# A change to a kernel

A Trainium2 kernel in raw Bass for eight cores. Each change is traced through the code before it is run; then its result is given, and at the end why.

## The inputs

From the reference program:

~~~python
D_MODEL = 1024
BATCH = 1
SEQ = 512
DEPTH = 2
CHUNK = 128
D_SGU = D_MODEL
SGU_GROUPS = 8
SGU_GC = D_SGU // SGU_GROUPS
D_POOL = D_MODEL
POOL_WINDOWS = (2, 4, 8, 16)
POOL_GROUPS = len(POOL_WINDOWS)
POOL_GC = D_POOL // POOL_GROUPS
D_CONV = D_MODEL
CONV_WIDTH = 31
N_BRANCH = 3
D_FF = -(-8 * D_MODEL // (3 * 256)) * 256
EPS = 1e-6
OFF_U = 0
OFF_V = OFF_U + D_SGU
OFF_POOL = OFF_V + D_SGU
OFF_GLU = OFF_POOL + D_POOL
OFF_GATE = OFF_GLU + 2 * D_CONV
D_IN = OFF_GATE + N_BRANCH * D_MODEL
kernel_name = "hybrid_sgu_pool_conv_adaln_block"
_drawn_inputs = setup_inputs
def setup_inputs(seed: int = 0) -> dict:
    key = jax.random.key(seed)
    ks = jax.random.split(key, 32)
    L, D = DEPTH, D_MODEL
    def nrm(k, shape, scale):
        return jax.random.normal(k, shape, dtype=jnp.float32) * scale
    return {
        "x": nrm(ks[0], (BATCH, SEQ, D), 1.0),
        "c": nrm(ks[1], (BATCH, D), 1.0),
        "w_ada": nrm(ks[2], (L, D, 6 * D), 0.5 * D ** -0.5),
        "b_ada": nrm(ks[3], (L, 6 * D), 0.01),
        "g_mix": 1.0 + nrm(ks[4], (L, D), 0.1),
        "w_in": nrm(ks[5], (L, D, D_IN), D ** -0.5),
        "b_in": nrm(ks[6], (L, D_IN), 0.01),
        "sgu_ln_g": 1.0 + nrm(ks[7], (L, D_SGU), 0.1),
        "sgu_ln_b": nrm(ks[8], (L, D_SGU), 0.01),
        "sgu_w_s": nrm(ks[9], (L, SGU_GROUPS, CHUNK, CHUNK), 0.5 * CHUNK ** -0.5),
        "sgu_b_s": 1.0 + nrm(ks[10], (L, SGU_GROUPS, CHUNK), 0.1),
        "w_pa": nrm(ks[11], (L, D_SGU, D), D_SGU ** -0.5),
        "pool_w": nrm(ks[12], (L, POOL_GROUPS, POOL_GC, POOL_GC), POOL_GC ** -0.5),
        "pool_scale": 1.0 + nrm(ks[13], (L, D_POOL), 0.1),
        "w_pb": nrm(ks[14], (L, D_POOL, D), D_POOL ** -0.5),
        "conv_w": nrm(ks[15], (L, CONV_WIDTH, D_CONV), CONV_WIDTH ** -0.5),
        "conv_b": nrm(ks[16], (L, D_CONV), 0.01),
        "conv_ln_g": 1.0 + nrm(ks[17], (L, D_CONV), 0.1),
        "conv_ln_b": nrm(ks[18], (L, D_CONV), 0.01),
        "w_pc": nrm(ks[19], (L, D_CONV, D), D_CONV ** -0.5),
        "w_out": nrm(ks[20], (L, D, D), D ** -0.5),
        "g_ffn": 1.0 + nrm(ks[21], (L, D), 0.1),
        "w_ffn_in": nrm(ks[22], (L, D, 2 * D_FF), D ** -0.5),
        "w_ffn_out": nrm(ks[23], (L, D_FF, D), D_FF ** -0.5),
        "g_final": 1.0 + nrm(ks[24], (D,), 0.1),
    }
def setup_inputs(seed=0):
    import zlib
    import numpy as np
    out = dict(_drawn_inputs(seed))
    spreads = {}
    factors = {'b_ada': 3.554,
     'b_in': 8.0,
     'sgu_ln_g': 8.0,
     'sgu_ln_b': 64.0,
     'sgu_b_s': 3.361,
     'conv_b': 8.0,
     'conv_ln_g': 3.247,
     'conv_ln_b': 42.214,
     'pool_scale': 3.109}
    for name, (base, spread) in spreads.items():
        noise = np.random.default_rng([zlib.crc32(name.encode()), seed]).standard_normal(out[name].shape)
        drawn = base * np.exp(spread * noise) if base else spread * noise
        out[name] = __import__('jax').numpy.asarray(drawn.astype(out[name].dtype))
    for name, factor in factors.items():
        out[name] = (out[name] * factor).astype(out[name].dtype)
    return out
~~~

## The kernel

This version passes the check below. Parts that the changes do not touch are left out, as marked.

~~~python
import concourse.bass as bass
from concourse import mybir
import numpy as np
from contextlib import ExitStack
CORES = 8
P = 128
D = 1024
S = 512
DEPTH = 2
CT = D // P
D_FF = 2816
FT = D_FF // P
CHUNK = 128
OWN = S // CORES
TAPS = 31
PAD = TAPS - 1
ZW = PAD + P
WINDOWS = (2, 4, 8, 16)
EPS = 1e-6
# ... lines 20 to 26 stand in the diff
SPLIT_ROWS = 6
W, E = "W", "E"
TILES = ((W, E), (W,))
IN_BLOCK = {"U": 0, "V": 2, "P": 4, "A": 6, "G": 8, "T0": 10, "T1": 12, "T2": 14}
IN_ROWS = 16
GT_ROW = {2: 16, 5: 18}
ROWS = 32
BLOCKS = (["G0", "A0", "G1", "A1", "V0", "V1", "P0", "P1", "U0", "U1", "T00", "T01", "T10", "PA0", "PA1", "POOL", "T11", "T20",
           "PB0", "PB1", "T21", "PC0", "PC1", "OUT0", "OUT1"]
          + [f"{k}{i}" for i in range(SILU_PAIRS) for k in ("FG", "FU")] + ["FGU", "FO"])
UNITS_OF = {b: 2 for b in BLOCKS} | {"POOL": 1, "FO": FT // 2}
# ... lines 38 to 61 stand in the diff
        for b in BLOCKS:
            out += [("a", *u) for u in ADA_BEFORE.get((l, b), [])]
            out += [("w", l, b, q) for q in range(UNITS_OF[b])]
    return out
STREAM = stream()
WEIGHT_UNITS = [u for u in STREAM if u[0] == "w"]
FIRST, LAST = {}, {}
for _k, (_, _l, _b, _q) in enumerate(WEIGHT_UNITS):
    FIRST.setdefault((_l, _b), 2 * _k)
# ... lines 71 to 76 stand in the diff
        if _b == "PB0":
            RESULTS += [("mean", _l), ("var", _l)]
        RESULTS += [("ada", *u) for u in ADA_AFTER[_l, _b]]
STAGES = {b: n for n, names in enumerate((("G0", "A0", "G1"), ("A1", "V0", "V1", "P0", "P1"),
                                          ("U0", "U1", "T00", "T01", "T10", "PA0", "PA1", "POOL", "T11", "PB0", "PB1"),
                                          ("T20", "T21", "PC0", "PC1", "OUT0", "OUT1"), ("FO",))) for b in names}
FFN_STAGE = 5
WHOLE_H = ("U0", "U1", "T00", "T01", "T10", "T11")
AHEAD = ((3, 6, 6, 6, 2, 6), (6, 6, 6, 6, 4, 6))
AHEAD_LAST = {"PC1": 5, "OUT1": 4}
def stage(b):
    return STAGES.get(b, FFN_STAGE)
def ahead(l, b):
    return min(AHEAD[l][stage(b)], AHEAD_LAST.get(b, LEAD))
def paired(l, b):
    return l == DEPTH - 1 and b not in BOTH_TILES
# ... lines 93 to 96 left out
PLACE = {s: n for n, s in enumerate(SPLIT)}
INSTANCES = []
for _l in range(DEPTH):
    for _b in BLOCKS:
        if _b in BOTH_TILES:
            INSTANCES += [(_l, _b, t) for t in TILES[_l]]
        elif _b in ("POOL", "FO"):
# ... lines 104 to 118 left out
for _l in range(DEPTH):
# ... lines 120 to 131 left out
FIX, COL = {}, {}
_n = 0
for _name, _k in (("c", CT), ("eps", 1), ("valid", 2), ("sel", 40), ("ident", P), ("ones", P), ("mean", P),
                  ("band", 4 * 2 * P), ("mask", 2 * P)):
# ... lines 136 to 140 left out
for _name, _k in (("g_mix", CT), ("g_ffn", CT), ("b_sh_m", CT), ("b_sc_m", CT), ("b_sh_f", CT), ("b_sc_f", CT),
                  ("conv_b", CT), ("conv_g", CT), ("conv_lb", CT), ("pool_scale", CT), ("b_s", 8), ("conv_w", CT * TAPS)):
# ... lines 143 to 148 left out
for _l, _from in ((0, FIRST[0, "A1"]), (1, FIRST[1, "V0"] + 1)):
# ... lines 150 to 152 left out
        for _k in range(_n):
# ... lines 154 to 158 left out
    def at(self, *event):
        return self.h, self.value[event]
    def up(self, *event):
        self.seen += self.unit
        assert self.value[event] == self.seen, (event, self.seen)
        return self.h, self.unit
def trunk(nc, x_in, fixed, cols, brows, ln_rows, final_row, ws, weights, out):
# ... lines 166 to 168 left out
    def place(name, width, dt=f32, offset=None):
        if offset is None:
            offset = top[0]
            top[0] += -(-4 * width // 32) * 32
        return nc.alloc_sbuf_tensor_at(name, [P, width], dt, offset=offset)
# ... lines 174 to 180 left out
    h = {W: place("h", 2 * D, f32r)}
    h_whole = place("h_whole", D, offset=x_e_at)
    r1 = top[0]
    r2, r3, r4 = r1 + 8 * D, r1 + 16 * D, r1 + 24 * D
    h[E] = place("h_e", D, f32r)
    half = place("half", 2 * NB)
    v = {W: place("v_w", D), E: place("v_e", D)}
    p = {W: place("p_w", D), E: place("p_e", D)}
    z = {W: place("z_w", D), E: place("z_e", D)}
    xn_e = place("xn_e", D, offset=r2)
    um, cv = place("um", 2 * D, f32r, r1), place("cv", 2 * D, f32r, r2)
    po, pool_op = place("po", 2 * D, f32r, r3), place("pool_op", 2 * D, f32r, r4)
    mg = place("mg", 2 * D, f32r, r1)
    ff = place("ff", 2 * FT * P, f32r, r1)
    all_of = {kind: place(f"{kind}_all", width, offset=at) for kind, width, at in (
        ("h2", D // 2, h_at), ("um", D // 2, r1), ("cv", D // 2, r2), ("po", D // 2, r3), ("pool", D // 2, r4), ("m", D // 2, r1),
        ("act", FT * OWN, r2))}
    zc = place("zc", CT * ZW)
    acc_at = top[0]
    acc = place("conv", D)
    brow_raw = place("brow_raw", DEPTH * NB, offset=acc_at)
    u = place("u", D)
    gates_at = top[0]
    gates = place("gates", 3 * D)
    ln_gb = place("ln_gb", 2 * D, offset=gates_at)
    g_final = place("g_final", D, offset=gates_at)
    tmp_at = top[0]
# ... lines 208 to 215 stand in the diff
    sel = place("sel", 40, f32r)
    cact = place("cact", CT)
    ada = place("ada", 6 * CT)
    gain = place("gain", 2 * CT)
    bn = place("bn", 2 * 12)
    mv, ms, warm = place("mv", 4), place("ms", 2), place("warm", 1)
    rstd, vstd = place("rstd", 2), place("vstd", 2)
    cstd = place("cstd", P)
    psum = nc.alloc_psum_tensor("psum", [P, 8 * NB], f32)
    def bank(b):
        return psum[:, NB * b:NB * (b + 1)]
    def acc_bank(l, b, t):
        return bank(NUMBER[l, b, t] % BANKS)
    def turn_bank(l, kind, t, h):
        return bank(BANKS + TURN[l, kind, t, h] % 2)
    ADA_BANK, RESULT_BANK = 6, 7
    def blk(t, k, w=NB):
        return t[:, k * w:(k + 1) * w]
    def c1(t, k):
        return t[:, k:k + 1]
    def three(t, a):
        return t.rearrange("p (a t) -> p a t", a=a)
    def hi_slot(s):
        return blk(whi, PLACE[s] % RING, SLOT)
    ident = fix[:, FIX["ident"]:FIX["ident"] + P]
    eps = c1(fix, FIX["eps"])
    mean = fix[:, FIX["mean"]:FIX["mean"] + P]
# ... lines 243 to 246 left out
    def span(l):
        return (0, P) if l == 0 else (P - OWN, OWN)
# ... lines 249 to 264 left out
        at = lo * op.shape[1] // 2 + k * P
        return three(op[:, at:at + n * P], n)
    def operand_of(l, kind):
        return all_of[kind] if whole(l, kind) else OPERAND[kind](l, W)
    def tokens(l, kind, t, src, k, n=4):
        return three(src[:, k * P:(k + n) * P], n)[:, :, P - OWN if compact(l, kind, t) else 0:P]
    def own(l, t, k, n=4):
        o, w = span(l)
        return three(t[:, k * P:(k + n) * P], n)[:, :, o:o + w]
    def modulated_to(l, kind, t):
        return h_whole if (kind, t) == ("h", W) else tmp_b
    def turn_width(kind, h):
        return NB // 2 if kind == "act" and h == SILU_PAIRS else NB
    ctx = ExitStack()
    with ctx:
        def sem(name):
            return ctx.enter_context(nc.semaphore(name))
        def signal(name, events, unit=1):
            return Signal(sem(name), events, unit)
        layers = range(DEPTH)
        first_in, fix_in, cols_in, brow_in, xw_in, xe_in = (sem(n) for n in ("first_in", "fix_in", "cols_in", "brow_in", "xw_in", "xe_in"))
        ws_in, ln_in, final_in, out_done = (sem(n) for n in ("ws_in", "ln_in", "final_in", "out_done"))
        raw_in = [sem(f"raw_in{k}") for k in range(RAW)]
        ws_masked = signal("ws_masked", [(l,) for l in layers])
        consts_ready = sem("consts_ready")
        hi_done = signal("hi_done", [(s,) for s in SPLIT])
        act_read = signal("act_read", [k for k in INSTANCES if (on_act(k[1]) or k[1] == "FGU")
                                       and not (stacked(*k) and k[1][0] == "P")])
        half_moved = signal("half_moved", STACKED)
# ... lines 294 to 300 stand in the diff
        vstd_ready = signal("vstd_ready", [(l, t) for l in layers for t in TILES[l]])
        cstd_ready = signal("cstd_ready", [(l,) for l in layers])
        c_is_hi = signal("c_is_hi", [(0, h) for h in range(2)])
        lo_done = signal("lo_done", [(s,) for s in SPLIT])
        dve_read = signal("dve_read", [k for k in INSTANCES if (not on_act(k[1]) or stacked(*k)) and k != LAST_FO])
        half_used = signal("half_used", [k for k in STACKED if kept(k[1])])
        scaled = signal("scaled", MOD_TURNS)
        z_ready = signal("z_ready", [(0, j, E) for j in range(2)])
        blank = sem("blank")
        brow_ready = sem("brow_ready")
        xn_ready = signal("xn_ready", [(*k, j) for k in NORMS[:-1] for j in range(2)])
        ms_ready = signal("ms_ready", NORMS)
        v_var = signal("v_var", [(l, t) for l in layers for t in TILES[l]])
        v_ready = signal("v_ready", [(l, t) for l in layers for t in TILES[l]])
        op_lo = signal("op_lo", [t for t in SPLIT_TURNS if not whole(*t[:2])])
        um_ready = signal("um_ready", [(l, h) for l in layers for h in range(2)])
        zpad_ready = signal("zpad_ready", [(1,)])
        conv_ready = signal("conv_ready", [(l,) for l in layers])
        centered = signal("centered", [(l,) for l in layers])
# ... lines 320 to 334 stand in the diff
        def raw_arrived(n):
            return raw_in[n % RAW], 16 * (n // RAW + 1)
        UNIT_AT = {}
        wn = 0
        for n, unit in enumerate(STREAM):
            if unit[0] == "w":
                UNIT_AT[2 * wn] = UNIT_AT[2 * wn + 1] = n
                wn += 1
        def raw_slot(s, t=raw):
            return t[:, UNIT_AT[s] % RAW * UNIT + s % 2 * SLOT:UNIT_AT[s] % RAW * UNIT + (s % 2 + 1) * SLOT]
# ... lines 345 to 348 left out
        def _(sp):
# ... lines 350 to 352 left out
            for n, unit in enumerate(STREAM):
                if n == 2:
                    sp.dma_start(x[W][:, :], x_in[0, :, :]).then_inc(xw_in, 16)
                    sp.dma_start(x[E][:, :], x_in[1, :, :]).then_inc(xe_in, 16)
                    sp.dma_start(col[:, :], cols[:, :]).then_inc(cols_in, 16)
                    sp.dma_start(brow_raw[0:2 * ROWS, :], brows[:, :]).then_inc(brow_in, 16)
                if unit == ("w", 0, "A0", 0):
                    sp.dma_start(fix[:, N_FIRST:N_FIX], fixed[:, N_FIRST:N_FIX]).then_inc(fix_in, 16)
                    sp.dma_start(ln_gb[:, :], ln_rows[0:1, :].to_broadcast([P, 2 * D])).then_inc(ln_in, 16)
                    sp.dma_start(wsT[:, :], ws[0, :, :]).then_inc(ws_in, 16)
                if unit == ("w", 0, "FG4", 0):
                    sp.wait_ge(*turn_done.at(0, "m", W, 1))
                    sp.dma_start(ln_gb[:, :], ln_rows[1:2, :].to_broadcast([P, 2 * D])).then_inc(ln_in, 16)
                    sp.dma_start(wsT[:, 0:8 * P], ws[1, :, 0:8 * P]).then_inc(ws_in, 16)
                if unit == ("w", 1, "FG4", 0):
                    sp.wait_ge(*turn_done.at(1, "m", W, 1))
                    sp.dma_start(g_final[:, :], final_row[0:1, :].to_broadcast([P, D])).then_inc(final_in, 16)
                if n >= RAW:
                    if STREAM[n - RAW][0] == "w":
                        sp.wait_ge(*slot_done.at(last_slot_of[n - RAW]))
                    else:
                        sp.wait_ge(*ada_used.at(*STREAM[n - RAW][1:]))
# ... lines 375 to 377 left out
                sp.dma_start(blk(raw, n % RAW, UNIT), weights[n, :, :]).then_inc(raw_in[n % RAW], 16)
# ... lines 379 to 383 left out
        def _(act):
            A = nc.scalar.activation
            state = {"hi": 0}
            def high_parts(upto):
                for s in range(state["hi"], min(upto, SLOTS)):
                    if direct(s):
                        continue
                    act.wait_ge(*raw_arrived(UNIT_AT[s]))
                    if PLACE[s] >= RING:
                        act.wait_ge(*slot_done.at(SPLIT[PLACE[s] - RING]))
                    nc.scalar.copy(hi_slot(s), raw_slot(s)).then_inc(*hi_done.up(s))
                state["hi"] = max(state["hi"], min(upto, SLOTS))
            def move_half(l, b, t):
                k = STACKED.index((l, b, t))
                if k >= 2:
                    prev = STACKED[k - 2]
                    act.wait_ge(*(half_used if kept(prev[1]) else dve_read).at(*prev))
                nc.scalar.copy(blk(half, k % 2)[P - OWN:P, :], acc_bank(l, b, t)[0:OWN, :]).then_inc(*half_moved.up(l, b, t))
# ... lines 402 to 411 stand in the diff
                        ada_rows(al, vec)
                high_parts(LAST[l, b] + ahead(l, b) + 1)
            def block_is_done(l, b):
                ahead_of(l, b)
                act.wait_ge(*slot_done.at(LAST[l, b]))
            def function(l, b, t, to, func):
# ... lines 418 to 424 left out
            def root(l, kind, t):
                n = 1 if t == E else 0
                act.wait_ge(*ms_ready.at(l, kind, t))
                A(c1(rstd, n), c1(ms, n), ACT.Sqrt, bias=eps).then_inc(*std_ready.up(l, kind, t))
            def modulated_hi(l, kind, t, h_):
                act.wait_ge(*scaled.at(l, kind, t, h_))
                nc.scalar.copy(operand(l, kind, t, HI, 4 * h_), tokens(l, kind, t, modulated_to(l, kind, t), 4 * h_)).then_inc(*op_hi.up(l, kind, t, h_))
            def plain_hi(l, kind, h_):
                n = turn_width(kind, h_) // P
                act.wait_ge(*turn_done.at(l, kind, W, h_))
                nc.scalar.copy(operand(l, kind, W, HI, 4 * h_, n),
                               tokens(l, kind, W, turn_bank(l, kind, W, h_), 0, n)).then_inc(*op_hi.up(l, kind, W, h_))
            def gate_rows(l, b):
                for al, vec, j in ADA_AFTER[l, b]:
                    if vec in GT_ROW:
                        act.wait_ge(*ada_summed.at(al, vec, j))
                        nc.scalar.copy(blk(gt[vec], j), bank(RESULT_BANK)).then_inc(*gt_ready.up(al, vec, j))
            act.wait_ge(first_in, 16)
            A(cact[:, :], fix[:, FIX["c"]:FIX["c"] + CT], ACT.Silu).then_inc(consts_ready, 1)
            nc.scalar.copy(sel[:, :], fix[:, FIX["sel"]:FIX["sel"] + 40]).then_inc(consts_ready, 1)
# ... lines 445 to 448 left out
            for l in range(DEPTH):
                nc.scalar.copy(brow[l][0:2 * ROWS, :], brow_raw[0:2 * ROWS, l * NB:(l + 1) * NB]).then_inc(consts_ready, 1)
            ada_rows(*ADA_FIRST[1])
            for l in range(DEPTH):
# ... lines 453 to 459 left out
                def z_columns(j):
                    for t in TILES[l]:
# ... lines 462 to 464 left out
                        nc.scalar.copy(to, of).then_inc(*z_moved.up(l, "z", t, j))
# ... lines 466 to 489 left out
                for j in range(2):
                    block_is_done(l, f"P{j}")
                    nc.scalar.copy(blk(p[W], j), acc_bank(l, f"P{j}", W)).then_inc(*act_read.up(l, f"P{j}", W))
# ... lines 493 to 517 left out
                passed_on("PA0")
                passed_on("PA1")
                block_is_done(l, "POOL")
                for j in range(2):
                    if stacked(l, "POOL", j):
                        move_half(l, "POOL", j)
                    else:
                        nc.scalar.copy(blk(tmp_a, j), acc_bank(l, "POOL", j)).then_inc(*act_read.up(l, "POOL", j))
                gate_rows(l, "POOL")
                for j in range(2):
                    act.wait_ge(*turn_done.at(l, "po", W, j))
                    for c in range(4):
                        i = A(operand(l, "po", W, HI, 4 * j + c, 1), tokens(l, "po", W, turn_bank(l, "po", W, j), c, 1), ACT.Copy,
                              scale=column(l, "pool_scale", 4 * j + c))
# ... lines 532 to 537 stand in the diff
                act.wait_ge(*var_done.at(l))
                A(cstd[:, 0:n], bank(RESULT_BANK)[:, 0:n], ACT.Sqrt, bias=eps).then_inc(*cstd_ready.up(l))
                passed_on("PB0")
                act.wait_ge(*c_norm.at(l))
                for k in range(CT):
                    to = operand(l, "cv", W, HI, k, 1) if whole(l, "cv") else own(l, tmp_b, k, 1)
                    A(to, own(l, acc, k, 1), ACT.Silu,
                      bias=column(l, "conv_lb", k), scale=column(l, "conv_g", k)).then_inc(*silu_ready.up(l, k))
                for j in range(0 if whole(l, "cv") else 2):
                    act.wait_ge(*silu_ready.at(l, 4 * j + 3))
                    nc.scalar.copy(operand(l, "cv", W, HI, 4 * j), own(l, tmp_b, 4 * j)).then_inc(*c_is_hi.up(l, j))
                passed_on("PB1")
                gate(2, 1)
                passed_on("PC0")
                if not stacked(l, "PC1", W):
                    passed_on("PC1")
                    plain_hi(l, "m", 0)
                else:
                    high_parts(LAST[l, "PC1"] + LEAD + 1)
                    plain_hi(l, "m", 0)
                    passed_on("PC1")
                high_parts(LAST[l, "PC1"] + RING + 1)
                plain_hi(l, "m", 1)
                A(warm[:, :], eps, ACT.Sqrt)
                passed_on("OUT0")
                passed_on("OUT1")
# ... lines 564 to 595 left out
        def _(dve):
# ... lines 597 to 602 left out
            def feed(upto):
                while state["unit"] < len(STREAM) and state["slot"] < upto:
                    n = state["unit"]
                    if STREAM[n][0] == "a":
                        state["unit"] += 1
                        continue
                    s = state["slot"]
                    if not direct(s):
                        dve.wait_ge(*hi_done.at(s))
                        V.tensor_tensor(lo_slot(s), raw_slot(s), hi_slot(s).bitcast(f32),
                                        ALU.subtract).then_inc(*lo_done.up(s))
                    conv(s)
                    state["slot"] += 1
                    if state["slot"] % 2 == 0:
                        state["unit"] += 1
            def feed_block(l, b):
                feed(LAST[l, b] + ahead(l, b))
            def ada_columns(al, vec):
                a = ada[:, vec * CT:(vec + 1) * CT]
# ... lines 622 to 629 stand in the diff
                    at = al * N_COL + COL[name]
                    then(V.tensor_scalar(g, a, 1.0, None, ALU.add))
                    then(V.tensor_tensor(g, g, col[:, at:at + CT], ALU.mult))
            def after(l, b):
                for al, vec, _ in ADA_AFTER[l, b]:
                    if vec not in GT_ROW:
                        ada_columns(al, vec)
            def sum_half(l, b, t, to, signal_it=True):
                k = STACKED.index((l, b, t))
                dve.wait_ge(*half_moved.at(l, b, t))
                V.tensor_tensor(to, acc_bank(l, b, t)[P - OWN:P, :], blk(half, k % 2)[P - OWN:P, :],
                                ALU.add).then_inc(*dve_read.up(l, b, t))
            def kept_sum(l, b, t):
                to = blk(half, STACKED.index((l, b, t)) % 2)[P - OWN:P, :]
# ... lines 644 to 654 left out
            def normalize(l, kind, t, to):
                n = 1 if t == E else 0
                then(V.bn_aggr(mv[:, 2 * n:2 * n + 2], bn[:, 12 * n:12 * n + 12]))
                V.scalar_tensor_tensor(out=c1(ms, n), in0=c1(mv, 2 * n), scalar=c1(mv, 2 * n), in1=c1(mv, 2 * n + 1),
                                       op0=ALU.mult, op1=ALU.add).then_inc(*ms_ready.up(l, kind, t))
                dve.wait_ge(*std_ready.at(l, kind, t))
                then(V.reciprocal(c1(rstd, n), c1(rstd, n)))
                for j in range(2 if to is not None else 0):
                    V.tensor_scalar(blk(to, j), blk(x[t], j), c1(rstd, n), None, ALU.mult).then_inc(*xn_ready.up(l, kind, t, j))
# ... lines 664 to 694 left out
            def conv(s):
# ... lines 696 to 715 left out
                if past == 2 * TAPS:
                    dve.wait_ge(conv_step, state["conv"])
                    V.memset(c1(bn, 0), 0.0).then_inc(*conv_ready.up(l))
            def mask_mixing(l):
# ... lines 720 to 722 left out
                for k in range(len(TILES[l])):
                    w3 = three(blk(wsT, k, 8 * P), 8)
                    mask = fix[:, FIX["mask"] + k * P:FIX["mask"] + (k + 1) * P]
                    i = V.tensor_tensor(w3, w3, three(mask, 1).to_broadcast([P, 8, P]), ALU.mult)
                i.then_inc(*ws_masked.up(l))
            def residual(l, b, j, vec):
                t, r = (j, rows(l)) if b == "FO" else (W, rows(l))
                dve.wait_ge(*gt_ready.at(l, vec, j))
                to = blk(tmp_b, j)[r, :]
                if (l, b, t) == LAST_FO:
                    dve.wait_ge(*half_moved.at(l, b, t))
                    moved = blk(half, STACKED.index((l, b, t)) % 2)[r, :]
# ... lines 735 to 740 left out
                else:
                    V.tensor_tensor(to, acc_bank(l, b, t)[r, :], blk(gt[vec], j)[r, :], ALU.mult).then_inc(*dve_read.up(l, b, t))
                    dve.wait_ge(*dve_read.at(l, b, t))
                then(V.tensor_tensor(blk(x[W], j)[r, :], blk(x[W], j)[r, :], to, ALU.add))
                then(statistics(W, 0, j))
            for l in range(DEPTH):
                V.memset(brow[l][2 * ROWS:P, :].bitcast(f32), 0.0).then_inc(brow_ready, 1)
# ... lines 748 to 754 stand in the diff
                    i = statistics(t, 1 if t == E else 0, j)
                then(i)
                normalize(0, "n1", t, xn_e if t == E else tmp_a)
            dve.wait_ge(consts_ready, 2 + DEPTH)
            for l in range(DEPTH):
                lo = brow[l][ROWS:2 * ROWS, :]
                V.tensor_tensor(lo, brow_raw[ROWS:2 * ROWS, l * NB:(l + 1) * NB], lo.bitcast(f32),
                                ALU.subtract).then_inc(brow_ready, 1)
            dve.wait_ge(cols_in, 16)
            for al, vec in ADA_FIRST:
                ada_columns(al, vec)
            for l in range(DEPTH):
# ... lines 767 to 771 left out
                feed(FIRST[l, "G0"] + ahead(l, "G0"))
                if l:
                    V.memset(three(zc[:, :], CT)[:, :, 0:PAD], 0.0).then_inc(*zpad_ready.up(1))
                for j in range(2):
                    feed_block(l, f"G{j}")
                    for k, t in enumerate(TILES[l]):
# ... lines 778 to 780 left out
                    for k, t in enumerate(TILES[l]):
# ... lines 782 to 810 left out
                for j in range(2):
# ... lines 812 to 817 left out
                    for k, t in list(enumerate(TILES[l]))[j:j + 1]:
# ... lines 819 to 824 left out
                        V.tensor_tensor(vt, vt, ln_gb[rt, D:2 * D], ALU.add).then_inc(*v_ready.up(l, t))
# ... lines 826 to 848 left out
                def branch(br, j):
# ... lines 850 to 860 left out
                    if br:
                        i = V.tensor_tensor(blk(gates, j)[r, :], blk(gates, j)[r, :], g, ALU.add)
# ... lines 863 to 867 left out
                feed_block(l, "POOL")
                for j in range(2):
                    function_input(l, "POOL", j, blk(tmp_a, j))
                after(l, "POOL")
                feed_block(l, "T11")
                for j in range(0 if whole(l, "po") else 2):
                    dve.wait_ge(*op_hi.at(l, "po", W, j))
                    for c in range(4):
                        ct = 4 * j + c
                        i = V.scalar_tensor_tensor(out=operand(l, "po", W, LO, ct, 1),
                                                   in0=tokens(l, "po", W, turn_bank(l, "po", W, j), c, 1),
                                                   scalar=column(l, "pool_scale", ct),
                                                   in1=operand(l, "po", W, HI, ct, 1).bitcast(f32), op0=ALU.mult, op1=ALU.subtract)
                    i.then_inc(*op_lo.up(l, "po", W, j))
                function_input(l, "T11", W, blk(gates, 3))
                after(l, "T11")
# ... lines 884 to 889 stand in the diff
                V.tensor_tensor(a3, a3, three(bank(RESULT_BANK)[:, 0:n], 1).to_broadcast([P, CT, n]),
                                ALU.subtract).then_inc(*centered.up(l))
                feed_block(l, "PB0")
                dve.wait_ge(*cstd_ready.at(l))
                then(V.reciprocal(cstd[:, 0:n], cstd[:, 0:n]))
                V.tensor_tensor(a3, a3, three(cstd[:, 0:n], 1).to_broadcast([P, CT, n]), ALU.mult).then_inc(*c_norm.up(l))
                branch(1, 0)
                after(l, "PB0")
                feed_block(l, "PB1")
# ... lines 899 to 903 left out
                after(l, "PB1")
                feed_block(l, "T21")
                function_input(l, "T21", W, blk(gates, 5))
                after(l, "T21")
                branch(2, 0)
                after(l, "PC0")
                feed_block(l, "PC1")
                if stacked(l, "PC1", W):
# ... lines 912 to 958 left out
        def _(pe):
# ... lines 960 to 1006 left out
            def gemm(l, b, operands, ready, bias=None, between={}, apart=False):
                if b not in ADA_IN_GAP:
                    ada_units(l, b)
                for t in operands:
                    free_bank(l, b, t)
                    if bias is not None:
                        k = bias + 20 * stacked(l, b, t)
                        pe.matmul(acc_bank(l, b, t), c1(sel, k).to_broadcast([P, P]), brow[l][:, :], start=True, stop=False)
                def slot(q, t, op):
                    for k in range(2):
                        kt = 2 * q + k
                        first, last = (q == 0, q == 3) if paired(l, b) else (kt == 0, kt == CT - 1)
                        i = products(l, b, t, acc_bank(l, b, t), op, kt, FIRST[l, b] + q, k, NB, first and bias is None, last)
                    return i
                order = [[(q, t) for t in operands] for q in range(4)]
                if apart:
                    order = [[(q, W)] for q in range(4)] + [[(q, E)] for q in range(4)]
                for group in order:
                    for q, t in group:
                        if q % 2 == 0 and ready:
                            pe.wait_ge(*ready[t][q // 2])
                        if t == W:
                            slot_ready(FIRST[l, b] + q)
                        i = slot(q, t, operands[t])
                    if t == list(operands)[-1]:
                        i.then_inc(*slot_done.up(FIRST[l, b] + q))
                    if q in between:
                        between[q]()
                for al, vec, j in ADA_AFTER[l, b]:
                    ada_sum(al, vec, j)
            def ada_unit(l, vec, q):
                k = VECTORS.index((l, vec))
                if q == 0 and k:
                    pe.wait_ge(*ada_kept.at(*VECTORS[k - 1]))
# ... lines 1041 to 1050 stand in the diff
                    ada_unit(al, vec, q)
            def free_result(*use):
                n = RESULTS.index(use)
                if n:
                    prev = RESULTS[n - 1]
                    if prev[0] == "mean":
                        pe.wait_ge(*centered.at(prev[1]))
                    elif prev[0] == "var":
                        pe.wait_ge(*cstd_ready.at(prev[1]))
                    elif prev[2] in GT_ROW:
                        pe.wait_ge(*gt_ready.at(*prev[1:]))
# ... lines 1062 to 1077 stand in the diff
                    return (scaled if kind == "h2" else op_hi).at(l, kind, t, j)
                return op_lo.at(l, kind, t, j)
            def halves(l, kind, t=W):
                return [operand_ready(l, kind, t, j) for j in range(2)]
            def w_in(l, b, tiles, **more):
                gemm(l, b, {t: h_whole if paired(l, b) else h[t] for t in tiles}, {t: halves(l, "h", t) for t in tiles}, IN_BLOCK[b[:-1]] + int(b[-1]), **more)
            def channel_mean(src, n, o):
                for ct in range(CT):
                    i = pe.matmul(bank(RESULT_BANK)[:, 0:n], mean, src[:, ct * P + o:ct * P + o + n], start=ct == 0, stop=ct == CT - 1)
# ... lines 1087 to 1093 stand in the diff
                for t in TILES[l]:
                    if l == 0:
                        al, vec = ADA_FIRST[0 if t == W else 1]
                        for q in range(VEC_UNITS):
                            ada_unit(al, vec, q)
                        if t == E:
                            for al, vec in ADA_FIRST:
                                ada_sum(al, vec)
# ... lines 1102 to 1104 left out
                if l == 0:
                    pe.wait_ge(brow_ready, 2 * DEPTH)
                    pe.wait_ge(blank, 3)
                w_in(l, "G0", TILES[l], apart=l == 0)
                w_in(l, "A0", TILES[l])
# ... lines 1110 to 1113 left out
                w_in(l, "G1", TILES[l], between={1: lambda: z_turns(0)})
                w_in(l, "A1", TILES[l])
                w_in(l, "V0", TILES[l])
                z_turns(1)
                w_in(l, "V1", TILES[l])
                w_in(l, "P0", TILES[l])
# ... lines 1120 to 1140 left out
                for j in range(2):
                    start_turn(l, "pool", W, j)
                    for c in range(4):
                        ct = 4 * j + c
                        for k, t in enumerate(TILES[l]):
# ... lines 1146 to 1149 left out
                for j in range(2):
                    gemm(l, f"PA{j}", {W: operand_of(l, "um")}, {W: halves(l, "um")})
                for al, vec, q in ADA_BEFORE.get((l, "POOL"), []):
                    ada_unit(al, vec, q)
                for j in range(2):
                    s = FIRST[l, "POOL"] + j
                    free_bank(l, "POOL", j)
                    slot_ready(s)
                    pe.wait_ge(*operand_ready(l, "pool", W, j))
                    for g in range(2):
                        for k in range(2):
                            i = products(l, "POOL", j, blk(acc_bank(l, "POOL", j), g, 2 * P), operand_of(l, "pool"), 4 * j + 2 * g + k,
                                         s, 2 * g + k, 2 * P, k == 0 or paired(l, "POOL"), k == 1 or paired(l, "POOL"))
                    i.then_inc(*slot_done.up(s))
                for al, vec, j in ADA_AFTER[l, "POOL"]:
                    ada_sum(al, vec, j)
                def po_turns():
# ... lines 1167 to 1184 stand in the diff
                    transposes(l, "m", W, j, blk(gates, j))
                for j in range(2):
                    gemm(l, f"PC{j}", {W: operand_of(l, "cv")}, {W: [silu_ready.at(l, 4 * k + 3) if whole(l, "cv") else c_is_lo.at(l, k) for k in range(2)]}, between={2: lambda: m_turn(0)} if j else {})
                for j in range(2):
                    gemm(l, f"OUT{j}", {W: operand_of(l, "m")}, {W: halves(l, "m")}, between={} if j else {1: lambda: m_turn(1)})
                ada_units(l, "FG0")
                for j in range(2):
# ... lines 1192 to 1197 left out
                for i in range(SILU_PAIRS):
                    gemm(l, f"FG{i}", {W: operand_of(l, "h2")}, {W: halves(l, "h2")})
                    if i:
                        act_turn(i - 1)
                    gemm(l, f"FU{i}", {W: operand_of(l, "h2")}, None)
                gemm(l, "FGU", {W: operand_of(l, "h2")}, None)
# ... lines 1204 to 1206 left out
                def ff_rows(kt, j):
                    s = FIRST[l, "FO"] + kt
                    return products(l, "FO", j, acc_bank(l, "FO", j), operand_of(l, "act"), kt, s, j, NB,
                                    kt == 0, kt == FT - 1)
                for kt in range(FT if l == DEPTH - 1 else FT - SPLIT_ROWS):
                    if kt == 4:
                        act_turn(SILU_PAIRS)
                    if kt % 4 == 0:
                        pe.wait_ge(*operand_ready(l, "act", W, kt // 4))
# ... lines 1216 to 1218 left out
                    i.then_inc(*slot_done.up(FIRST[l, "FO"] + kt))
                if l == DEPTH - 1:
                    break
                for kt in range(FT - SPLIT_ROWS, FT):
                    if kt % 4 == 0:
                        pe.wait_ge(*operand_ready(l, "act", W, kt // 4))
# ... lines 1225 to 1227 left out
                for kt in range(FT - SPLIT_ROWS, FT):
                    ff_rows(kt, 1).then_inc(*slot_done.up(FIRST[l, "FO"] + kt))
# ... lines 1230 to 1249 left out
def kernel(x, c, w_ada, b_ada, g_mix, w_in, b_in, sgu_ln_g, sgu_ln_b, sgu_w_s, sgu_b_s, w_pa, pool_w, pool_scale,
# ... lines 1251 to 1284 left out
        for vec, row in GT_ROW.items():
# ... lines 1286 to 1288 left out
    sel = np.zeros((P, 40), f)
    for k in range(20):
        sel[k, k] = sel[ROWS + k, k] = 1.0
        sel[k, 20 + k] = sel[ROWS + k, 20 + k] = 0.5
    arrays = []
    for core in range(CORES):
# ... lines 1295 to 1299 left out
        for tile, s0 in ((0, e0 + P), (1, e0)):
            for a in range(0, P, OWN):
                for b in range(0, P, OWN):
                    s, t = s0 + a, e0 + P + b
                    if s >= 0 and s // CHUNK == t // CHUNK:
                        part = sgu_w_s[:, :, t % CHUNK:t % CHUNK + OWN, s % CHUNK:s % CHUNK + OWN]
                        ws[:, a:a + OWN, tile, :, b:b + OWN] = part.transpose(0, 3, 1, 2)
        first = (e0 + P) % CHUNK
        col = np.concatenate([np.concatenate([
# ... lines 1309 to 1319 left out
    args = [nc.dram_tensor(k, a.shape, _mybir.dt.float32, kind="ExternalInput").ap() for k, a in arrays[0].items()]
    args.append(nc.dram_tensor("y_out", (OWN, D), _mybir.dt.float32, kind="ExternalOutput").ap())
# ... lines 1322 to 1324 left out
~~~

## The check

Each version is built for the chip and then run in the instruction-level simulator with its race detector on. The run must end, and the outputs must be finite and agree with the reference within bounds. A version can fail by a data race, a semaphore race, a deadlock, NaN or inf, wrong values, a read of memory that it has not written, or a refusal by the build. The simulator fills memory that was never written with NaN and refuses most reads of bytes that still belong to an earlier tile.

## Change 1, to the kernel above

~~~diff
--- before.py
+++ after.py
@@ -20,7 +20,7 @@
 NB = 512
 UNIT = 2048
 SLOT = UNIT // 2
-RAW = 9
+RAW = 10
 RING = 7
 LEAD = RING - 1
 SILU_PAIRS = 5
@@ -38,24 +38,26 @@
 BOTH_TILES = ("V0", "V1", "P0", "P1", "G0", "A0", "G1", "A1")
 SH_M, SC_M, GT_M, SH_F, SC_F, GT_F = range(6)
 VEC_UNITS = 4
+QUARTER = D // 4
+KEPT = 3
 ADA_BEFORE = {(0, "G0"): [(0, SH_M, q) for q in range(4)] + [(0, SC_M, q) for q in range(4)]}
 for _l, _vector, _blocks in (
         (0, (0, GT_M), ("A0", "A0", "G1", "G1")), (0, (0, SH_F), ("A1", "A1", "V0", "V1")),
         (0, (0, SC_F), ("P0", "P0", "P1", "U0")), (0, (1, SH_M), ("U1", "T00", "T01", "T10")),
-        (0, (1, SC_M), ("PA0", "PA1", "POOL", "T11")), (0, (0, GT_F), ("FG0",) * 4), (1, (1, GT_M), ("G0",) * 4),
-        (1, (1, SH_F), ("A1", "V1", "P1", "U1")), (1, (1, SC_F), ("T01", "PA0", "POOL", "T20")), (1, (1, GT_F), ("FG0",) * 4)):
+        (0, (1, SC_M), ("PA0", "PA1", "POOL", "T11")), (0, (1, SC_F), ("T20", "PB0", "PB1", "T21")),
+        (0, (1, GT_F), ("PC0", "PC1", "OUT0", "OUT1")), (0, (0, GT_F), ("FG0",) * 4), (1, (1, GT_M), ("G0",) * 4),
+        (1, (1, SH_F), ("A1", "V1", "P1", "U1"))):
     for _q, _b in enumerate(_blocks):
         ADA_BEFORE.setdefault((_l, _b), []).append((*_vector, _q))
 ADA_FIRST = [(0, SH_M), (0, SC_M)]
 ADA_IN_GAP = ("G0", "FG0")
 ADA_AFTER = {(_l, _b): [] for _l in range(DEPTH) for _b in BLOCKS}
-for _l in range(DEPTH):
-    for _k, _b in enumerate(BLOCKS):
-        for _al, _v, _q in ADA_BEFORE.get((_l, _b), []):
-            if _q == VEC_UNITS - 1 and (_l, _b) != (0, "G0"):
-                ADA_AFTER[_l, BLOCKS[_k + 1]].append((_al, _v, 0))
-                if _v in GT_ROW:
-                    ADA_AFTER[_l, BLOCKS[_k + 2]].append((_al, _v, 1))
+for _l, _vector, _blocks in (
+        (0, (0, GT_M), ("A1", "V0")), (0, (0, SH_F), ("P0",)), (0, (0, SC_F), ("U1",)), (0, (1, SH_M), ("PA0",)),
+        (0, (1, SC_M), ("T20",)), (0, (0, GT_F), ("FU0", "FG1")), (0, (1, SC_F), ("FG3",)), (1, (1, GT_M), ("A0", "G1")),
+        (1, (1, GT_F), ("V0", "V1")), (1, (1, SH_F), ("T00",))):
+    for _q, _b in enumerate(_blocks):
+        ADA_AFTER[_l, _b].append((*_vector, _q))
 def stream():
     out = []
     for l in range(DEPTH):
@@ -71,6 +73,7 @@
     LAST[_l, _b] = 2 * _k + 1
 SLOTS = 2 * len(WEIGHT_UNITS)
 VECTORS = [(l, v) for _, l, v, q in (u for u in STREAM if u[0] == "a") if q == 0]
+SUMS = [(*v, 0) for v in ADA_FIRST] + [u for _l in range(DEPTH) for _b in BLOCKS for u in ADA_AFTER[_l, _b]]
 RESULTS = [("ada", *v, 0) for v in ADA_FIRST]
 for _l in range(DEPTH):
     for _b in BLOCKS:
@@ -208,8 +211,8 @@
     tmp_a, tmp_b = place("tmp_a", D), place("tmp_b", D)
     sig = place("sig", 4 * NB, offset=tmp_at)
     gt = {GT_M: place("gt_m", D), GT_F: place("gt_f", D)}
-    ada_part = place("ada_part", 2 * NB)
-    pair = place("pair", 2)
+    ada_part = place("ada_part", KEPT * QUARTER)
+    quad = place("quad", 4)
     wsT = place("ws_t", 2 * 8 * P)
     fix, col = place("fix", N_FIX), place("col", DEPTH * N_COL)
     brow = [place(f"brow{l}", NB, f32r) for l in range(DEPTH)]
@@ -294,7 +297,7 @@
         op_hi = signal("op_hi", [t for t in SPLIT_TURNS if not (whole(*t[:2]) and t[1] == "h2")])
         z_moved = signal("z_moved", [t for t in TURNS if t[1] == "z"])
         ada_kept = signal("ada_kept", VECTORS)
-        gt_ready = signal("gt_ready", [(l, vec, h) for l, vec in VECTORS if vec in GT_ROW for h in range(2)])
+        gt_ready = signal("gt_ready", [u for u in SUMS if u[1] in GT_ROW])
         sq_ready = signal("sq_ready", [(l,) for l in layers])
         silu_ready = signal("silu_ready", [(l, k) for l in layers for k in range(CT)])
         std_ready = signal("std_ready", NORMS)
@@ -320,15 +323,15 @@
         c_norm = signal("c_norm", [(l,) for l in layers])
         c_is_lo = signal("c_is_lo", [(0, h) for h in range(2)])
         merged = signal("merged", [(l, j) for l in layers for j in range(2)])
-        pair_ready = sem("pair_ready")
-        ada_read = signal("ada_read", [k for k in VECTORS if k[1] not in GT_ROW])
+        quad_ready = sem("quad_ready")
+        ada_read = signal("ada_read", [u[:2] for u in SUMS if u[1] not in GT_ROW])
         conv_step = sem("conv_step")
         dve_step = sem("dve_step")
         y_ready = sem("y_ready")
         slot_done = signal("slot_done", [(s,) for s in range(SLOTS)])
         turn_done = signal("turn_done", TURNS)
         ada_used = signal("ada_used", [u[1:] for u in STREAM if u[0] == "a"])
-        ada_summed = signal("ada_summed", [(l, vec, h) for l, vec in VECTORS for h in range(2 if vec in GT_ROW else 1)])
+        ada_summed = signal("ada_summed", SUMS)
         mean_done = signal("mean_done", [(l,) for l in layers])
         var_done = signal("var_done", [(l,) for l in layers])
         fo_half = signal("fo_half", [(0,)])
@@ -402,10 +405,10 @@
             def ada_rows(l, vec):
                 k = VECTORS.index((l, vec))
                 act.wait_ge(*ada_used.at(l, vec, VEC_UNITS - 1))
-                if k >= 2:
-                    pl, pv = VECTORS[k - 2]
+                if k >= KEPT:
+                    pl, pv = VECTORS[k - KEPT]
                     act.wait_ge(*ada_summed.at(pl, pv, 1 if pv in GT_ROW else 0))
-                nc.scalar.copy(blk(ada_part, k % 2), bank(ADA_BANK)).then_inc(*ada_kept.up(l, vec))
+                nc.scalar.copy(blk(ada_part, k % KEPT, QUARTER), bank(ADA_BANK)[:, 0:QUARTER]).then_inc(*ada_kept.up(l, vec))
             def ahead_of(l, b):
                 for al, vec, q in ADA_BEFORE.get((l, b), []):
                     if q == VEC_UNITS - 1 and (al, vec) not in ADA_FIRST:
@@ -532,6 +535,7 @@
                     i.then_inc(*op_hi.up(l, "po", W, j))
                 gate(1, 1)
                 gate(2, 0)
+                high_parts(FIRST[l, "PB0"] + ahead(l, "T20") + 2)
                 act.wait_ge(*centered.at(l))
                 A(own(l, tmp_b, 0, CT), own(l, acc, 0, CT), ACT.Square).then_inc(*sq_ready.up(l))
                 o, n = span(l)
@@ -622,8 +626,8 @@
                 bias = {SH_M: "b_sh_m", SC_M: "b_sc_m", SH_F: "b_sh_f", SC_F: "b_sc_f"}[vec]
                 at = al * N_COL + COL[bias]
                 dve.wait_ge(*ada_summed.at(al, vec, 0))
-                summed = bank(RESULT_BANK)[:, 0:CT].rearrange("p (c h) -> p h c", h=2)
-                V.tensor_tensor(three(a, 2), summed, three(col[:, at:at + CT], 2), ALU.add).then_inc(*ada_read.up(al, vec))
+                summed = bank(RESULT_BANK)[:, 0:CT].rearrange("p (c j) -> p j c", j=4)
+                V.tensor_tensor(three(a, 4), summed, three(col[:, at:at + CT], 4), ALU.add).then_inc(*ada_read.up(al, vec))
                 dve.wait_ge(*ada_read.at(al, vec))
                 if vec in (SC_M, SC_F):
                     g, name = (gain[:, 0:CT], "g_mix") if vec == SC_M else (gain[:, CT:2 * CT], "g_ffn")
@@ -748,7 +752,7 @@
             for t in (v[E], p[E], z[E]):
                 V.memset(t[0:P - OWN, :], 0.0).then_inc(blank, 1)
             dve.wait_ge(first_in, 16)
-            V.tensor_tensor(pair[:, :], ident[:, 0:P:64], ident[:, 32:P:64], ALU.add).then_inc(pair_ready, 1)
+            V.tensor_copy(quad[:, :], ident[:, 0:P:32]).then_inc(quad_ready, 1)
             for t, arrived in ((W, xw_in), (E, xe_in)):
                 dve.wait_ge(arrived, 16)
                 for j in range(2):
@@ -884,6 +888,7 @@
                 feed_block(l, "T20")
                 function_input(l, "T20", W, blk(gates, 4))
                 after(l, "T20")
+                feed(FIRST[l, "PB0"] + ahead(l, "T20") + 2)
                 o, n = span(l)
                 a3 = own(l, acc, 0, CT)
                 dve.wait_ge(*mean_done.at(l))
@@ -1041,10 +1046,10 @@
                 n = STREAM.index(("a", l, vec, q))
                 pe.wait_ge(*raw_arrived(n))
                 w = blk(raw, n % RAW, UNIT)
-                for j in range(4):
-                    half, odd = divmod(j, 2)
-                    i = pe.matmul(bank(ADA_BANK)[32 * j:32 * j + 32, :], c1(cact, 2 * q + odd).to_broadcast([P, 32]),
-                                  blk(w, 2 * odd + half), start=q == 0, stop=q == VEC_UNITS - 1)
+                for kt in (2 * q, 2 * q + 1):
+                    for j in range(4):
+                        i = pe.matmul(bank(ADA_BANK)[32 * j:32 * j + 32, 0:QUARTER], c1(cact, kt).to_broadcast([P, 32]),
+                                      blk(w, 4 * (kt % 2) + j, QUARTER), start=kt == 0, stop=kt == CT - 1)
                 i.then_inc(*ada_used.up(l, vec, q))
             def ada_units(l, b):
                 for al, vec, q in ADA_BEFORE.get((l, b), []):
@@ -1062,16 +1067,18 @@
                     else:
                         pe.wait_ge(*ada_read.at(*prev[1:3]))
             def ada_sum(l, vec, j=0):
-                part = blk(ada_part, VECTORS.index((l, vec)) % 2)
+                part = blk(ada_part, VECTORS.index((l, vec)) % KEPT, QUARTER)
                 free_result("ada", l, vec, j)
                 pe.wait_ge(*ada_kept.at(l, vec))
                 if vec in GT_ROW:
-                    pe.matmul(bank(RESULT_BANK), c1(pair, j).to_broadcast([P, P]), part, start=True, stop=False)
-                    pe.matmul(bank(RESULT_BANK), c1(sel, GT_ROW[vec] + j).to_broadcast([P, P]), brow[l][:, :],
-                              start=False, stop=True).then_inc(*ada_summed.up(l, vec, j))
+                    pe.matmul(bank(RESULT_BANK), c1(sel, GT_ROW[vec] + j).to_broadcast([P, P]), brow[l][:, :], start=True, stop=False)
+                    for k in range(2):
+                        i = pe.matmul(blk(bank(RESULT_BANK), k, QUARTER), c1(quad, 2 * j + k).to_broadcast([P, P]), part,
+                                      start=False, stop=k == 1)
+                    i.then_inc(*ada_summed.up(l, vec, j))
                 else:
-                    for c in range(4):
-                        i = pe.matmul(blk(bank(RESULT_BANK), c, 2), blk(part, c, P), pair[:, 0:2], start=True, stop=True)
+                    for c in range(2):
+                        i = pe.matmul(blk(bank(RESULT_BANK), c, 4), blk(part, c, P), quad[:, 0:4], start=True, stop=True)
                     i.then_inc(*ada_summed.up(l, vec, 0))
             def operand_ready(l, kind, t, j):
                 if whole(l, kind):
@@ -1087,7 +1094,7 @@
                 return i
             pe.wait_ge(first_in, 16)
             pe.wait_ge(consts_ready, 1)
-            pe.wait_ge(pair_ready, 1)
+            pe.wait_ge(quad_ready, 1)
             for l in range(DEPTH):
                 if l:
                     ada_units(l, "G0")
@@ -1167,18 +1174,19 @@
                     for j in range(2):
                         pe.wait_ge(*(dve_read if stacked(l, "POOL", j) else act_read).at(l, "POOL", j))
                         transposes(l, "po", W, j, blk(tmp_a, j))
+                o, n = span(l)
+                def average():
+                    pe.wait_ge(*conv_ready.at(l))
+                    free_result("mean", l)
+                    channel_mean(acc, n, o).then_inc(*mean_done.up(l))
                 def variance():
                     free_result("var", l)
                     pe.wait_ge(*sq_ready.at(l))
                     channel_mean(tmp_b, n, o).then_inc(*var_done.up(l))
                 w_in(l, "T11", (W,), between={2: po_turns})
                 w_in(l, "T20", (W,))
-                o, n = span(l)
-                pe.wait_ge(*conv_ready.at(l))
-                free_result("mean", l)
-                channel_mean(acc, n, o).then_inc(*mean_done.up(l))
-                gemm(l, "PB0", {W: operand_of(l, "po")}, {W: halves(l, "po")}, between={2: variance})
-                gemm(l, "PB1", {W: operand_of(l, "po")}, {W: halves(l, "po")})
+                gemm(l, "PB0", {W: operand_of(l, "po")}, {W: halves(l, "po")}, between={1: average})
+                gemm(l, "PB1", {W: operand_of(l, "po")}, {W: halves(l, "po")}, between={0: variance})
                 w_in(l, "T21", (W,))
                 def m_turn(j):
                     pe.wait_ge(*merged.at(l, j))
~~~

### Trace

1. Hunks in order.
- `RAW = 10`: one more raw slot of UNIT 2048 fp32 (8192 B per partition), one more `raw_in` semaphore.
- Constants `QUARTER = 256`, `KEPT = 3`; `ADA_BEFORE` moves (1,SC_F) and (1,GT_F) into layer 0; `ADA_AFTER` becomes an explicit table.
- `SUMS` list: order of the sums.
- `ada_part` 1024 to 768 columns; `pair` (2) becomes `quad` (4).
- `gt_ready`, `ada_read`, `ada_summed` are ordered by `SUMS`; `pair_ready` becomes `quad_ready`.
- `ada_rows`: ring of 3, copies 256 columns.
- ACT: `high_parts(FIRST[l,"PB0"] + ahead(l,"T20") + 2)` before `centered`.
- DVE: `ada_columns` sums in fours; `quad` copied from `ident[:, 0:P:32]`; `feed(...)` before `mean_done`.
- PE: `ada_unit` uses 8 matmuls of 256 columns; `ada_sum` is rewritten; `average` moves inside PB0 after q=1, `variance` inside PB1 after q=0.

2. Space. Growth: raw +8192 B; `ada_part` 4096 to 3072, so -1024; `quad` 16 B is padded to 32 as `pair` was. The net is +7168 B per partition. The base total cannot be formed, since `fix`, `col` and `raw` placements are partly left out. No finding can be drawn from the printed lines.

3. Vector order in the stream. Layer 0: G0 gives (0,SH_M), (0,SC_M); A0..G1 (0,GT_M); A1..V1 (0,SH_F); P0,P1,U0 (0,SC_F); U1..T10 (1,SH_M); PA0,PA1,POOL,T11 (1,SC_M); T20,PB0,PB1,T21 (1,SC_F); PC0,PC1,OUT0,OUT1 (1,GT_F); FG0 (0,GT_F). `BLOCKS` has order T11, T20, PB0, PB1, T21, PC0, PC1, OUT0, OUT1, so every list is monotone. Layer 1: G0 (1,GT_M); A1,V1,P1,U1 (1,SH_F). `VECTORS` indices: 0 SH_M0, 1 SC_M0, 2 GT_M0, 3 SH_F0, 4 SC_F0, 5 SH_M1, 6 SC_M1, 7 SC_F1, 8 GT_F1, 9 GT_F0, 10 GT_M1, 11 SH_F1. All 12 are present.

4. Ring of three: k waits for the sum of k-3. Sum positions: GT_M0 at A1,V0; SH_F0 P0; SC_F0 U1; SH_M1 PA0; SC_M1 T20; GT_F0 FU0,FG1; SC_F1 FG3; GT_M1 A0,G1 of layer 1; GT_F1 V0,V1; SH_F1 T00.
- k=8 (kept after OUT1) needs k=5, summed at PA0.
- k=9 (after FG0) needs k=6, summed at T20.
- k=10 (after G0 of layer 1) needs k=7, summed at FG3 of layer 0.
- k=11 (after U1) needs k=8, summed at V1.
All are earlier in PE order.

5. Overwrite of a part before its sum? SC_F1 k=7 lies in slot 1; the next user of slot 1 is k=10, which waits `ada_summed.at(1,SC_F,0)`. GT_F1 k=8 is slot 2, next k=11, which waits half 1. GT_F0 k=9 is slot 0 and has no successor at 12. This closes on the `if k >= KEPT` wait.

6. `ADA_BANK` reuse: `ada_unit` with q=0 waits `ada_kept` of k-1. For k=9, FG0's four units need k=8 kept. ACT runs `ada_rows` inside `ahead_of(l, b)` for the block whose `ADA_BEFORE` holds q=3, so OUT1 for k=8, before FG0's call. Its `ada_used` event is raised by PE ahead of OUT1's gemm. No cycle.

7. Premature use of GT_F: is one `gt[GT_F]` buffer overwritten early? GT_F1 is now computed in layer 0, but summed at V0,V1 of layer 1. ACT `gate_rows` copies there, after layer 0's FO residual, which reads `gt[GT_F]`. Does ACT order that copy behind DVE's read? ACT at layer 1 V0 follows G0 on PE, which needs `h`, which needs the norm after the layer-0 residual. `residual` uses `gt[vec]` for j=0,1 with `dve_read` on the FO instances, then statistics and `normalize`, and `xn_ready` comes later. So the copy is behind. GT_M1 at A0,G1 of layer 1 is read after OUT of layer 0. Ordered.

8. Premature use of SC_F: `ada_columns` for (1,SC_F) now runs at FG3 of layer 0 and writes `ada[SC_F]` and `gain[CT:2CT]`. The readers of layer 0's `gain` are the h2 modulation, done before FG0's q=2 matmuls can start. Similarly (1,SH_M) is written at PA0 and (1,SC_M) at T20, after layer 0's "h" modulation. SH_F1 at T00 of layer 1 follows layer 0's h2. Are the modulation readers on DVE? `scaled` is a DVE signal, in the same queue as `ada_columns`. The modulation completes before FG3's sum since that gemm waits for h2 through `op_hi`, `op_lo` or `scaled`. If the add of `SH` sits on DVE or ACT, its products are what those signals announce. Ordered.

9. Does every block in `ADA_AFTER` get its DVE `after` and ACT `gate_rows`? DVE prints `after` for POOL, T11, T20, PB0, PB1, T21 and PC0; the calls at P0, U1, PA0, FG3 and T00 are left out. `Signal.up` asserts order, so a missing call would show at build as a mismatch if a later `up` of the same signal follows, or else in the run as a wait that is never met. `gate_rows(l, b)` at FU0, FG1, A0, G1, V0, V1 is likewise unseen. In the old table, GT_M0's end at G1 gave A1 and V0; SH_F0 gave P0; SC_F0 U1; SH_M1 (T10) gave PA0; SC_M1 (T11) gave T20; GT_F0 gave FG0's successors FU0 and FG1; old GT_M1 gave A0,G1; SH_F1 from U1 gave T00; old SC_F1 from T20 gave PB0; old GT_F1 gave FU0,FG1 in layer 1. The new places are FG3 (layer 0) and V0,V1 (layer 1). V0 was already a GT place in layer 0; V1 never was, and FG3 never was a column place. The deciding calls sit in omitted lines; the two spots are noted, not judged.

10. `average` inside PB0: is there a cycle? PE runs q=0, q=1 (slots F, F+1 with F = `FIRST[l,"PB0"]`), then waits `conv_ready`. DVE raises it through `conv(s)` in `feed`; the earlier version waited for it before PB0 with only `feed_block(T20)`, i.e. slots below LAST+6 = F+5, so it is reached. ACT now feeds below F+8 (`ahead` for T20 is 6). Slot F+7 waits at most `slot_done` of F (RING 7), which PE raises at q=0 before `average`. PB0 needs po halves, and ACT and DVE issue them before these calls. No cycle.

11. `variance` after PB1 q=0 (slot F+4, already fed below F+8). PB0's q=2,3 need F+2, F+3, also fed. `free_result("var")` waits `centered`: DVE reaches it after `mean_done`. `sq_ready` follows `centered` on ACT. DVE then does `feed_block("PB0")` to below F+9; F+8's hi comes from ACT's `passed_on("PB0")`, after `var_done`, which needs only F+4. Closed. The bank of PB1 belonged earlier to POOL (turn banks sit at BANKS and BANKS+1 below banks 6 and 7), already drained.

12. Raw ring at the worst point: the last PB1 unit is ten stream units after a T11 unit, already consumed. OUT1's last unit is ten after PC0's first. Both closed by `slot_done.at(last_slot_of[n - RAW])`.

13. Arithmetic of `ada_unit`: unit = two kt of 1024 columns; `blk(w, 4*(kt%2)+j, 256)` is quarter j. Partitions 32j..32j+31 form one quadrant each, so `start=kt == 0` clears only its own, by the Trainium skill's PSUM page. ACT copies 256 written columns of all 128 partitions.

14. `ada_sum`, columns: out[m, 4c+j] = feature 256j+128c+m, kt = 2j+c. `"p (c j) -> p j c"` with `three(a, 4)` gives index 2j+c. Rows: the bias matmul with start=True writes all 512 columns and sets their bits; each quarter then accumulates with start=False onto its 256 columns, as that page's flag rules state. `quad` column 2j+k picks quarter 2j+k. Correct. `brow` was waited with `brow_ready` before G0, ahead of the first gate sum at A1. `quad` is written by DVE after `first_in`, and PE waits `quad_ready`.

15. `RESULTS` against PE order: SC_M1 at T20, then mean, var, with no sums at PB0 or PB1. In layer 1 the previous use is SH_F1 at T00. `free_result` chains correctly. Event order of `SUMS` matches the gemm order.

16. Step 2 can be approached if low parts overwrite `raw` in place (the `t=raw` argument suggests it) and the two x tiles take 4096 B each: raw 81920, whi 28672, x 8192, h 8192, r1 area 32768, zc 5056, acc and u 8192, gates 12288, tmp 8192, gt 8192, ada_part 3072, quad 32, wsT 8192, fix 6880, col 2688, brow 4096, and small tiles 1216: 227840 B. That lies below 229376 (224 KiB). The same sum for the earlier version is 220672 B, above the 208 KiB left after the scratch, so that scratch limit cannot be binding under this layout. It fits, though on partly unseen lines.

17. Weighing: no race, cycle or wrong index was found. Remaining risks are the tight space and the unseen `after`/`gate_rows` calls at FG3 and V1. The riskiest new access is the mean moved into PB0; it closes on `feed(FIRST[l, "PB0"] + ahead(l, "T20") + 2)` with its ACT partner. The forecast is a pass.

Verdict before the run: it passes the check (chance of passing: 80 in 100).

### Result

The version passed the check. It also gave the right result on a Trainium2 chip.

## Why change 1 passed

A near version deadlocked:

~~~text
DeadlockException: Deadlock detected!
simulate(): machine quiescent with 14 timeline(s) still parked — deadlock:
  Core 0: ACT waits for DVE, DVE waits for ACT.
  Core 0: ACT is stuck at I-854 (Activation, kernel.py:539): centered (Sem150) is 0 and must be >= 1. DVE I-2321 (TensorTensor, kernel.py:894) would add 1, but comes 2 instructions after I-2317, where DVE is stuck; 1 more instruction would add to it.
  Core 0: DVE is stuck at I-2317 (TensorTensor, kernel.py:615): hi_done (Sem122) is 64 and must be >= 65. ACT I-859 (TensorC
~~~

From that version to this one:

~~~diff
--- before.py
+++ after.py
@@ -536,4 +536,5 @@
                 gate(1, 1)
                 gate(2, 0)
+                high_parts(FIRST[l, "PB0"] + ahead(l, "T20") + 2)
                 act.wait_ge(*centered.at(l))
                 A(own(l, tmp_b, 0, CT), own(l, acc, 0, CT), ACT.Square).then_inc(*sq_ready.up(l))
~~~

The place most exposed is the early feed on the vector engine. With F = `FIRST[l, "PB0"]`, T20 ends at slot F-1 and `ahead(l, "T20")` is 6. `feed_block(l, "T20")` therefore stops below F+5, while the added `feed(FIRST[l, "PB0"] + ahead(l, "T20") + 2)` runs below F+8. Each split slot there first waits `hi_done`, and only after this feed does the queue issue the subtract that raises `centered`.

ACT's `high_parts(LAST[l, b] + ahead(l, b) + 1)` for T20 stops below F+6. Without the added `high_parts(FIRST[l, "PB0"] + ahead(l, "T20") + 2)`, ACT waits `centered` with F+6 and F+7 not split. The near run shows this: ACT is stuck with `centered` 0, DVE with `hi_done` 64 of 65. The subtract, I-2321, comes two instructions after the stuck I-2317, which likely is slot F+6's low part. `centered` at 0 means layer 0.

The line raises ACT's bound to F+8, the same as the bound of the added feed. Its last copy, F+7, waits at most for `slot_done` of F, which PE raises in PB0's q=0, before `average`. The deciding rule comes from the code: a queue must not wait on a result whose producer needs copies later in that queue.

The trace in hindsight. The forecast was right. Step 10 decided it: ACT and DVE both feed below F+8, and F+7 needs at most slot F. It did not say that the ACT line alone prevents the cycle.

Step 17 is false in "it closes on `feed(FIRST[l, "PB0"] + ahead(l, "T20") + 2)`": the mean needs `conv_ready`, which step 10 places within `feed_block(l, "T20")`, below F+5. The feed creates the risk; the `high_parts` line, the "ACT partner" that the same sentence names, closes it.

Step 9 left the calls at FG3 and V1 open, and step 16's total of 227840 B used left-out placements; the build and run settle that the calls suffice and the space fits. Step 11's bank history for PB1 rested on left-out lines.

To carry over. When a feed is moved ahead of a signal on one engine, compare its last slot with the last slot that the partner engine has prepared before its own wait on that signal.
